# A change to a kernel

A Trainium2 kernel in Tile. Each change is traced through the code before it is run; then its result is given, and at the end why.

## The inputs

From the reference program:

~~~python
D_MODEL = 1024
BATCH = 1
SEQ = 256
DEPTH = 2
ROPE_THETA = 500000.0
NORM_EPS = 1e-6
Q_BLOCK = 128
MLA_HEADS = 8
MLA_NOPE_DIM = 64
MLA_ROPE_DIM = 32
MLA_QK_DIM = MLA_NOPE_DIM + MLA_ROPE_DIM
MLA_V_DIM = 64
MLA_Q_RANK = 384
MLA_KV_RANK = 256
CONV_CH = 512
CONV_WIDTH = 31
NSA_HEADS = 8
NSA_KV_GROUPS = 2
NSA_HEAD_DIM = 64
NSA_ROPE_DIM = NSA_HEAD_DIM // 4
NSA_N_BRANCH = 3
CMP_BLOCK = 32
CMP_STRIDE = 16
CMP_HIDDEN = 128
SLC_BLOCK = 64
SLC_TOP_N = 16
WINDOW = 512
NSA_Q_BLOCK = 64
FORCED_BLOCK_SCORE = 1e6
N_MIXERS = 3
D_FF = 4 * D_MODEL
IN_SPLITS = (
    MLA_Q_RANK,
    MLA_KV_RANK,
    MLA_ROPE_DIM,
    2 * CONV_CH,
    NSA_HEADS * NSA_HEAD_DIM,
    2 * NSA_N_BRANCH * NSA_KV_GROUPS * NSA_HEAD_DIM,
    NSA_N_BRANCH * NSA_HEADS,
    N_MIXERS * D_MODEL,
)
D_IN = sum(IN_SPLITS)
SPLIT_IDX = tuple(int(v) for v in np.cumsum(IN_SPLITS)[:-1])
kernel_name = "hybrid_mla_conformer_nsa_block"
~~~

The reference program's inputs, by name, type and shape:

~~~text
x: float32 [1, 256, 1024]
g_mix: float32 [2, 1024]
w_in: float32 [2, 1024, 6072]
g_cq: float32 [2, 384]
g_ckv: float32 [2, 256]
w_uq: float32 [2, 384, 768]
w_ukv: float32 [2, 256, 1024]
g_q_mla: float32 [2, 96]
g_k_mla: float32 [2, 96]
w_o_mla: float32 [2, 512, 1024]
b_glu: float32 [2, 1024]
w_dw: float32 [2, 31, 512]
b_dw: float32 [2, 512]
g_conv_ln: float32 [2, 512]
b_conv_ln: float32 [2, 512]
w_conv_out: float32 [2, 512, 1024]
b_conv_out: float32 [2, 1024]
pe_cmp_k: float32 [2, 32, 64]
pe_cmp_v: float32 [2, 32, 64]
w_cmp_k1: float32 [2, 2048, 128]
w_cmp_k2: float32 [2, 128, 64]
w_cmp_v1: float32 [2, 2048, 128]
w_cmp_v2: float32 [2, 128, 64]
g_q_nsa: float32 [2, 64]
g_k_nsa: float32 [2, 64]
w_o_nsa: float32 [2, 512, 1024]
w_out: float32 [2, 1024, 1024]
g_ffn: float32 [2, 1024]
w_ff1: float32 [2, 1024, 4096]
w_ff2: float32 [2, 4096, 1024]
~~~

## The kernel

This version passes the check below. Parts that the changes do not touch are left out, as marked.

~~~python
from contextlib import ExitStack
import numpy as np
import concourse.bass as bass
import concourse.tile as tile
from concourse import mybir
from concourse._compat import with_exitstack
F32 = mybir.dt.float32
R32 = mybir.dt.float32r
BF16 = mybir.dt.bfloat16
I32 = mybir.dt.int32
AF = mybir.ActivationFunctionType
ALU = mybir.AluOpType
AX = mybir.AxisListType
P = 128
D = 1024
T = 256
NB = T // P
DEPTH = 2
EPS = 1e-6
H = 8
QK = 96
RM = 32
RN = 16
DH = 64
# ... lines 25 to 31 stand in the diff
_o = 0
for _n, _w in _COLS:
    COL[_n] = (_o, _w)
    _o += _w
NCOL = _o
# ... lines 37 to 42 left out
NROW = _o
_CST = [("ident", 128), ("cmask", 128), ("cosm", 64), ("sinm", 64), ("cosn", 32), ("sinn", 32),
# ... lines 45 to 50 left out
NCST = _o
# ... lines 52 to 56 left out
def trunk_kernel(ctx: ExitStack, tc: tile.TileContext, A, out, depth=DEPTH, dbg=None):
    nc = tc.nc
    cp = ctx.enter_context(tc.tile_pool(name="cp", bufs=1))
    lp = ctx.enter_context(tc.tile_pool(name="lp", bufs=2))
    wp = ctx.enter_context(tc.tile_pool(name="wp", bufs=3))
    ap_ = ctx.enter_context(tc.tile_pool(name="ap", bufs=1))
# ... lines 63 to 69 stand in the diff
    PA = 6
    RB = 5
    S1 = 6
    WB = 5
    mm = nc.tensor.matmul
    act = nc.scalar.activation
# ... lines 76 to 94 stand in the diff
    nc.gpsimd.memset(onesm, 1.0 / 512)
    cosm = C("cosm").rearrange("p (b r) -> p b r", b=NB)
    sinm = C("sinm").rearrange("p (b r) -> p b r", b=NB)
    cosn = C("cosn").rearrange("p (b r) -> p b r", b=NB)
    sinn = C("sinn").rearrange("p (b r) -> p b r", b=NB)
    cmpm = C("cmpm").rearrange("p (b c) -> p b c", b=NB)
    def raw(src, n):
        r = wp.tile([P, 1024], F32, tag="raw", name="raw", bufs=RB)[:, :n]
        nc.sync.dma_start(out=r, in_=src)
        return r
    def piece(src, k, ring=0, half=0):
        n = src.shape[-1]
        r = raw(src, n)
        if ring == 0:
            hi = wp.tile([P, 1024], R32, tag="hi", name="hi", bufs=WB)[:, :n]
            lo = wp.tile([P, 1024], R32, tag="lo", name="lo", bufs=WB)[:, :n]
        else:
            if half == 0:
                ring2[0] = (ap_.tile([P, 2048], R32, tag="big", name="hi2", bufs=4),
                            ap_.tile([P, 2048], R32, tag="big", name="lo2", bufs=4))
            hi, lo = (t[:, half * 1024:half * 1024 + n] for t in ring2[0])
        act(hi, r, AF.Copy)
        tt(out=lo, in0=r, in1=hi.bitcast(F32), op=ALU.subtract)
# ... lines 118 to 125 left out
    def gemm_a(ps, ah, al, wh, wl, ks, first=True, last=True):
        n = len(ks)
        for i, (kw, ka) in enumerate(ks):
            mm(ps, lhsT=ah(ka), rhs=wh(kw), start=(first and i == 0), stop=False)
            mm(ps, lhsT=ah(ka), rhs=wl(kw), start=False, stop=False)
            mm(ps, lhsT=al(ka), rhs=wh(kw), start=False, stop=(last and i == n - 1))
    def split(hi, lo, src, tmp_shape=None):
        act(hi, src, AF.Copy)
        tt(out=lo, in0=src, in1=hi.bitcast(F32), op=ALU.subtract)
    def rsqrt(v, p, n, name):
        s = stat(n, name + "_s", I32)
        y = stat(n, name + "_y")
        h = stat(n, name + "_h")
        t = stat(n, name + "_t")
        s, y, h, t = s[:p], y[:p], h[:p], t[:p]
        ts(out=s, in0=v.bitcast(I32), scalar1=1, scalar2=None, op0=ALU.logical_shift_right)
        ts(out=h, in0=v, scalar1=-0.5, scalar2=None, op0=ALU.mult)
        ts(out=y.bitcast(I32), in0=s, scalar1=-1, scalar2=0x5f3759df, op0=ALU.mult, op1=ALU.add)
        for _ in range(3):
            if n == 1:
                ts(out=t, in0=y, scalar1=y, scalar2=h, op0=ALU.mult, op1=ALU.mult)
                ts(out=y, in0=t, scalar1=1.5, scalar2=y, op0=ALU.add, op1=ALU.mult)
            else:
                tt(out=t, in0=y, in1=y, op=ALU.mult)
# ... lines 150 to 171 stand in the diff
        for i in range(2):
            act(q, x[:, b, i * 512:(i + 1) * 512], AF.Square, accum_out=s[:, i:i + 1])
        v = stat(1, name + "_v")
        tt(out=v, in0=s[:, 0:1], in1=s[:, 1:2], op=ALU.add)
        ts(out=v, in0=v, scalar1=1.0 / D, scalar2=EPS, op0=ALU.mult, op1=ALU.add)
        return v
    def bc(ap, shape):
        return ap.broadcast_to(shape)
    def rope(X, n, half, ct, st, name, eng=None):
# ... lines 181 to 183 left out
        a = sp.tile([P, n, r], F32, tag="ra%d" % (n * r), name=name + "_ra", bufs=2)[:p]
        c = sp.tile([P, n, r], F32, tag="rb%d" % (n * r), name=name + "_rb", bufs=2)[:p]
        ctb = bc(ct.rearrange("p (o r) -> p o r", o=1), [p, n, r])
        stb = bc(st.rearrange("p (o r) -> p o r", o=1), [p, n, r])
        eng.tensor_tensor(out=a, in0=X[:, :, 0:r], in1=ctb, op=ALU.mult)
        eng.tensor_tensor(out=c[:, :, 0:half], in0=X[:, :, half:r], in1=stb[:, :, 0:half], op=ALU.mult)
        eng.tensor_tensor(out=c[:, :, half:r], in0=X[:, :, 0:half], in1=stb[:, :, half:r], op=ALU.mult)
        eng.tensor_tensor(out=X[:, :, 0:r], in0=a, in1=c, op=ALU.add)
# ... lines 192 to 200 stand in the diff
        def Rw(n):
            o, w = ROW[n]
            return rows[:, o:o + w]
        def s2(shape, name, dt=F32):
            return sp.tile(shape, dt, tag="s2", bufs=S2, name=name)
        def s1(name):
            return sp.tile([P, T], F32, tag="s1", bufs=S1, name=name)
        def pa(name, dt=F32):
            return sp.tile([P, 512], dt, tag="pa", bufs=PA, name=name)
# ... lines 210 to 215 stand in the diff
            for b in range(nb):
                nc.gpsimd.tensor_tensor(out=ct[:, b], in0=cs[:, b], in1=g, op=ALU.mult)
                nc.gpsimd.tensor_tensor(out=st[:, b], in0=sn[:, b], in1=gs, op=ALU.mult)
            return ct, st
        tq_m = table(cosm, sinm, Rw("qm"), Rw("qms"), NB, RM, "tqm")
        tk_m = table(cosm, sinm, Rw("km"), Rw("kms"), NB, RM, "tkm")
        tq_n = table(cosn, sinn, Rw("qn"), Rw("qns"), NB, RN, "tqn")
        tk_n = table(cosn, sinn, Rw("kn"), Rw("kns"), NB, RN, "tkn")
        tk_c = table(C("cosc").rearrange("p (b r) -> p b r", b=1), C("sinc").rearrange("p (b r) -> p b r", b=1),
                     Rw("kn"), Rw("kns"), 1, RN, "tkc")
        hv = lp.tile([P, 18], F32, tag="hv", name="hv", bufs=1)
# ... lines 227 to 237 stand in the diff
            for kp in range(4):
                wh, wl = piece(A["wA%d" % i][l, kp], 2)
                for b in range(NB):
                    gemm_a(ps[b][:, :n], hA(hh, b), hA(hl, b), lambda k: wh[:, k, :], lambda k: wl[:, k, :],
# ... lines 242 to 244 left out
        def take(n):
            ps = psum("mm", "psB")
            res = []
            for m in range(n):
                i = bpos[0]
                bpos[0] += 1
                wh, wl = piece(A["wB"][l, i], 8)
                o = ps[:, m * T:(m + 1) * T]
                gemm_b(o, lambda k: wh[:, k, :], lambda k: wl[:, k, :], hB(hh), hB(hl), [(k, k) for k in range(8)])
                res.append((B_TILES[i], o))
            return res, ps
        kr = ap_.tile([P, NB, 32], F32, tag="kr", name="kr")
        sg = ap_.tile([P, NB, 24], F32, tag="sg", name="sg")
        kcv = [s2([P, 4, 2, DH], "kcv") for _ in range(NB)]
# ... lines 259 to 263 left out
        ts(out=sg, in0=sg, scalar1=0.5, scalar2=0.5, op0=ALU.mult, op1=ALU.add)
        vsw = ap_.tile([P, NB, 2, P], F32, tag="vsw", name="vsw")
# ... lines 266 to 268 left out
        for b in range(NB):
            pv = psA[b].rearrange("p (z v d) -> p z v d", z=2, v=2)
# ... lines 271 to 284 left out
        ts(out=nv, in0=nst.rearrange("p b n -> p (b n)"), scalar1=1.0 / DH, scalar2=EPS, op0=ALU.mult, op1=ALU.add)
        nr = rsqrt(nv, P, 24, "nr").rearrange("p (b n) -> p b n", b=NB)
        qTn = ap_.tile([P, 4, T], F32, tag="qTn", name="qTn")
        kTn = ap_.tile([P, 2, T], F32, tag="kTn", name="kTn")
        for b in range(NB):
            tt(out=qn[b], in0=qn[b], in1=bc(col(nr[:, b, 0:8]), [P, 8, DH]), op=ALU.mult)
            tt(out=ksw[:, b], in0=ksw[:, b], in1=bc(col(nr[:, b, 8:12]), [P, 4, DH]), op=ALU.mult)
            rope(qn[b], 8, RN // 2, tq_n[0][:, b], tq_n[1][:, b], "rqn")
            rope(ksw[:, b], 4, RN // 2, tk_n[0][:, b], tk_n[1][:, b], "rkn")
            pt = psum("at", "qTn_p")
            for j in range(4):
                nc.tensor.transpose(pt[:, j * P:(j + 1) * P], qn[b][:, 2 * j:2 * j + 2].rearrange("p g d -> p (g d)"), ident)
            act(qTn[:, :, b * P:(b + 1) * P], pt.rearrange("p (j t) -> p j t", j=4), AF.Copy, scale=hv[:, 17:18])
            pt = psum("at", "kTn_p")
            for z in range(2):
                nc.tensor.transpose(pt[:, z * P:(z + 1) * P], ksw[:, b, 2 * z:2 * z + 2].rearrange("p g d -> p (g d)"), ident)
            ts(out=kTn[:, :, b * P:(b + 1) * P], in0=pt[:, :2 * P].rearrange("p (z t) -> p z t", z=2),
               scalar1=K("nk"), scalar2=None, op0=ALU.mult)
        kbd = ap_.tile([P, 32], F32, tag="kbd", name="kbd")
        vbd = ap_.tile([P, 2, DH], F32, tag="vbd", name="vbd")
        PcT = ap_.tile([P, T], F32, tag="PcT", name="PcT")
# ... lines 306 to 312 stand in the diff
                act(KD[0:64, :, b * P:(b + 1) * P], ptv[0:64], AF.Copy)
                if b == 0:
                    act(KD[64:128, :, 0:P - 1], ptv[64:128, :, 1:P], AF.Copy)
                else:
                    act(KD[64:128, :, b * P - 1:(b + 1) * P - 1], ptv[64:128], AF.Copy)
            nc.gpsimd.memset(kbd, 0.0)
            for xi, (wn, pe, w2) in enumerate((("ck1", "pek", "ck2"), ("cv1", "pev", "cv2"))):
                G = s2([P, 16, 2, 16], "G")
                nc.gpsimd.memset(G.rearrange("p a g c -> p (a g c)"), 0.0)
                for ph in range(2):
                    src = KD[:, 2 * xi:2 * xi + 2, 16 * ph:16 * ph + 240].rearrange("p g (c a u) -> p a g c u", a=8, u=2)
                    for g in range(2):
# ... lines 325 to 331 stand in the diff
                th = stat(32, "cmpt")
# ... lines 333 to 339 stand in the diff
                    kx = kx2[:, 0]
                    kq = sp.tile([P, DH], F32, tag="kq", name="kq", bufs=1)[:32]
                    cs = stat(1, "css")
                    act(kx, p2[:32, :DH], AF.Copy, scale=0.5)
                    act(kq, p2[:32, :DH], AF.Square, scale=0.5, accum_out=cs[:32])
                    cv_ = stat(1, "csv")
                    ts(out=cv_[:32], in0=cs[:32], scalar1=1.0 / DH, scalar2=EPS, op0=ALU.mult, op1=ALU.add)
                    cr = rsqrt(cv_[:32], 32, 1, "cr")
# ... lines 348 to 354 stand in the diff
                        ts(out=kbd[sl, 16 * g:16 * g + 16], in0=p3[sl, 16 * g:16 * g + 16], scalar1=K("nk")[sl],
                           scalar2=None, op0=ALU.mult)
                else:
                    s4 = stat(128, "cmps4")
                    nc.vector.tensor_copy(s4.rearrange("p (r c) -> p r c", r=4),
                                          bc(s.rearrange("p (o c) -> p o c", o=1), [P, 4, 32]))
                    mm(p2[:, :DH], lhsT=s4, rhs=K(w2), start=True, stop=True)
# ... lines 362 to 368 stand in the diff
                    mm(pS[:, o:o + 32], lhsT=qTn[:, j, b * P:(b + 1) * P], rhs=kbd, start=True, stop=True)
            Pc = sp.tile([P, NB, 8, 16], F32, tag="Pc", name="Pc", bufs=1)
            tt(out=Pc, in0=pS[:, :256].rearrange("p (b n c) -> p b n c", b=NB, c=16),
               in1=bc(cmpm.rearrange("p b (o c) -> p b o c", o=1), [P, NB, 8, 16]), op=ALU.add)
            Pcf = Pc.rearrange("p b n c -> p (b n) c")
            cmx = stat(16, "cmx")
            nc.vector.tensor_reduce(out=cmx, in_=Pcf, axis=AX.X, op=ALU.max)
            ts(out=cmx, in0=cmx, scalar1=NEG * 0.1, scalar2=None, op0=ALU.max)
            tt(out=Pcf, in0=Pcf, in1=bc(col(cmx), [P, 16, 16]), op=ALU.subtract)
            act(Pcf, Pcf, AF.Exp)
            csm = stat(16, "csm")
            nc.vector.tensor_reduce(out=csm, in_=Pcf, axis=AX.X, op=ALU.add)
            ts(out=csm, in0=csm, scalar1=1e-30, scalar2=None, op0=ALU.max)
            crc = stat(16, "crc")
            nc.vector.reciprocal(crc, csm)
            sgv = sg.rearrange("p b (g j n) -> p b j g n", g=2, n=3)
            for b in range(NB):
# ... lines 386 to 464 stand in the diff
            ch, cl = (lambda i: cq[:, i] if i < 3 else ckv[:, i - 3]), (lambda i: cq[:, 3 + i] if i < 3 else ckv[:, i - 1])
            sqs = []
            for n in (1, 2, 2):
                res, _ = take(n)
                for (nm, i), o in res:
                    g = K("gcq", i) if nm == "cq" else K("gckv", i)
                    idx = len(sqs)
                    act(ch(idx), o, AF.Copy, scale=g)
                    stt(out=cl(idx), in0=o, scalar=g, in1=ch(idx).bitcast(F32), op0=ALU.mult, op1=ALU.subtract)
                    sq = s1("csq")
# ... lines 475 to 481 stand in the diff
                        mm(pss[:, o + b:o + b + 1], lhsT=sqs[i][:, b * P:(b + 1) * P], rhs=ones[:, 0:1],
                           start=(i == i0), stop=(i == i1 - 1))
            ts(out=cms[:, 0:2], in0=pss[:, 0:2], scalar1=EPS / 384, scalar2=EPS * EPS, op0=ALU.mult, op1=ALU.add)
            ts(out=cms[:, 2:4], in0=pss[:, 2:4], scalar1=1.0 / 256, scalar2=EPS, op0=ALU.mult, op1=ALU.add)
            rkv = rsqrt(cms[:, 2:4], P, 2, "rkv")
            return ch, cl, cms, rkv
        cA = lambda f, b: (lambda k: f(k)[:, b * P:(b + 1) * P])
        def mla_prep(ch, cl, cms, rkv):
            krs = stat(2, "krs")
            krr = ap_.tile([P, NB, 32], F32, tag="krr", name="krr")
            for b in range(NB):
                kq2 = stat(32, "krq")
                act(kq2, kr[:, b, :], AF.Square, accum_out=krs[:, b:b + 1])
                nc.gpsimd.tensor_copy(krr[:, b, :], kr[:, b, :])
                rope(krr[:, b:b + 1, :], 1, RM // 2, tk_m[0][:, b], tk_m[1][:, b], "rkr", nc.gpsimd)
# ... lines 497 to 503 stand in the diff
                dv = dst[:QK, 4 * i:4 * i + 4, b * P:(b + 1) * P]
                if on_act:
                    act(dv, ptv[:QK], AF.Copy, scale=vec[:QK])
                else:
                    ts(out=dv, in0=ptv[:QK], scalar1=vec[:QK], scalar2=None, op0=ALU.mult)
            wq = [piece(A["uq"][l, k], 1) for k in range(3)]
            for b in range(NB):
                mst = stat(8, "mst")
                xq = []
                for i in range(2):
                    ps = psum("mm", "uq")
                    gemm_a(ps[:, :384], cA(ch, b), cA(cl, b), lambda k: wq[k][0][:, 0, 384 * i:384 * i + 384],
                           lambda k: wq[k][1][:, 0, 384 * i:384 * i + 384], [(k, k) for k in range(3)])
                    sq = s2([P, 4, QK], "msq")
                    act(sq.rearrange("p h d -> p (h d)"), ps[:, :384], AF.Square)
                    xq.append(s2([P, 4, QK], "xq"))
                    act(xq[i].rearrange("p h d -> p (h d)"), ps[:, :384], AF.Copy)
                    nc.vector.tensor_reduce(out=mst[:, 4 * i:4 * i + 4], in_=sq, axis=AX.X, op=ALU.add)
                mv = stat(8, "mv")
                ts(out=mv, in0=mst, scalar1=1.0 / QK, scalar2=cms[:, b:b + 1], op0=ALU.mult, op1=ALU.add)
# ... lines 524 to 529 left out
            for b in range(NB):
# ... lines 531 to 546 left out
                for i in range(2):
                    rk = col(mr[:, 4 * i:4 * i + 4])
                    xk = s2([P, 4, QK], "xk")
                    tt(out=xk[:, :, RM:], in0=kn[:, 4 * i:4 * i + 4], in1=bc(rk, [P, 4, DH]), op=ALU.mult)
                    tt(out=xk[:, :, :RM], in0=bc(krr[:, b:b + 1, :], [P, 4, RM]), in1=bc(rk, [P, 4, RM]), op=ALU.mult)
                    heads_T(xk, i, b, kTm, K("vk"), True)
        def glu():
            upad = sp.tile([P, 4, T + 30], F32, tag="cv", name="upad", bufs=2)
            nc.gpsimd.memset(upad[:, :, 0:30], 0.0)
            for i in range(4):
# ... lines 557 to 560 left out
                stt(out=upad[:, i, 30:], in0=g_, scalar=1.0, in1=a_, op0=ALU.add, op1=ALU.mult)
            return upad
        def taps(ca, upad, k0, k1):
            for k in range(k0, k1):
                for i in range(4):
                    if k == 0:
                        ts(out=ca[:, i], in0=upad[:, i, 0:T], scalar1=K("wdw", 31 * i), scalar2=K("bdw", i),
                           op0=ALU.mult, op1=ALU.add)
                    else:
# ... lines 570 to 590 stand in the diff
                mm(prb[:, b * P:(b + 1) * P], lhsT=ones, rhs=dg, start=True, stop=True)
            yh = ap_.tile([P, 8, T], R32, tag="big", name="yh", bufs=4)
            yl = ap_.tile([P, 8, T], R32, tag="big", name="yl", bufs=4)
            for i in range(4):
                tt(out=ca[:, i], in0=ca[:, i], in1=prb[:, :T], op=ALU.mult)
# ... lines 596 to 598 left out
                stt(out=ca[:, i], in0=ct, scalar=1.0, in1=ca[:, i], op0=ALU.add, op1=ALU.mult)
                split(yh[:, i], yl[:, i], ca[:, i])
            return yh, yl
        gt = {}
        def gates(n):
            for _ in range(n):
                i = B_TILES[bpos[0]][1]
                if i % 8 == 0:
                    gt[i // 8] = ap_.tile([P, 8, T], F32, tag="big", name="gt", bufs=4)
                res, ps = take(2)
                act(gt[i // 8][:, i % 8:i % 8 + 2], ps.rearrange("p (m t) -> p m t", m=2), AF.Tanh, scale=0.5)
        upad = glu()
        ca = sp.tile([P, 4, T], F32, tag="cv", name="ca", bufs=2)
        lr = low_rank()
        compress_kv()
        oh = ap_.tile([P, 8, T], R32, tag="hh", name="oh", bufs=2)
# ... lines 615 to 638 stand in the diff
                if gi != 1:
                    gsl = gt[gi][:, c:c + 2].rearrange("p c t -> p (c t)")
                else:
                    res, ps = take(2)
                    assert res[0][0][1] == 8 + c
                    gsl = s2([P, 512], "gb")
                    act(gsl, ps, AF.Tanh, scale=0.5)
                wh, wl = piece(A[wn][l, c2], 4)
                ps = psum("mm", "wo")
                for u in range(2):
                    gemm_b(ps[:, u * T:(u + 1) * T], lambda k: wh[:, k, u * P:(u + 1) * P],
                           lambda k: wl[:, k, u * P:(u + 1) * P], hB(th_), hB(tl_), [(k, k + ko) for k in range(4)])
# ... lines 651 to 670 stand in the diff
        for b in range(NB):
            acc_pass(po4, held, mh, ml, 8, b)
            for n in range(2):
                xs = x[:, b, n * 512:(n + 1) * 512]
                stt(out=xs, in0=po4[b][n], scalar=0.5, in1=xs, op0=ALU.mult, op1=ALU.add)
            transposed(x[:, b], b, K("gffn"), h2, l2, "n2t")
        r2 = []
        for b in range(NB):
            v = sumsq_row(b, "n2")
# ... lines 680 to 686 stand in the diff
            ps = psum("mm", "ff1")
            for u in range(2):
                wh, wl = piece(A["ff1"][l, 2 * gi + u], 8)
                gemm_b(ps[:, u * T:(u + 1) * T], lambda k: wh[:, k, :], lambda k: wl[:, k, :], hB(h2), hB(l2),
                       [(k, k) for k in range(8)])
            r = s2([P, 512], "r")
            act(r, ps, AF.Relu)
            rhf, rlf = pa("rh", R32), pa("rl", R32)
            act(rhf, r, AF.Square)
            stt(out=r, in0=ps, scalar=0.0, in1=r, op0=ALU.max, op1=ALU.mult)
            tt(out=rlf, in0=r, in1=rhf.bitcast(F32), op=ALU.subtract)
# ... lines 698 to 700 left out
        for gi in range(NG):
            if gi + 1 < NG:
                rs.append(ff1(gi + 1))
            held.append([(2 * gi + u, u) + piece(A["ff2"][l, 2 * gi + u], 1, ring=1, half=u) for u in range(2)])
            if gi < NG - tail:
# ... lines 706 to 717 left out
def _lay(w, k, n):
    L, K_, N_ = w.shape
    return np.ascontiguousarray(w.reshape(L, k, P, N_ // n, n).transpose(0, 3, 2, 1, 4)).reshape(L, N_ // n, P, k * n)
def _rowsplit(w, k):
    L, K_, N_ = w.shape
    return np.ascontiguousarray(w.reshape(L, K_ // (P * k), k, P, N_).transpose(0, 1, 3, 2, 4)).reshape(L, K_ // (P * k), P, k * N_)
def _consts():
    f = np.float32
    c = np.zeros((P, NCST), f)
    def put(n, a):
        o, w = CST[n]
        c[:, o:o + w] = np.asarray(a, f).reshape(P, w)
    put("ident", np.eye(P))
    i = np.arange(P)
    put("cmask", np.where(i[None, :] > i[:, None], f(NEG), f(0)))
    def rot(pos, rot_dim):
        half = rot_dim // 2
        inv = np.power(f(500000.0), -np.arange(half, dtype=f) * f(2.0 / rot_dim)).astype(f)
        ang = pos.astype(f)[..., None] * inv
        cs, sn = np.cos(ang).astype(f), np.sin(ang).astype(f)
        return np.concatenate([cs, cs], -1), np.concatenate([-sn, sn], -1)
    pos = i[:, None] + P * np.arange(NB)[None, :]
    a, b = rot(pos, 32)
    put("cosm", a)
    put("sinm", b)
    a, b = rot(pos, 16)
    put("cosn", a)
    put("sinn", b)
    a, b = rot((i % 16) * 16 + 31, 16)
    put("cosc", a)
    put("sinc", b)
    cc = np.arange(16)
    ok = ((cc * 16 + 31)[None, None, :] <= pos[:, :, None]) & (cc < NCMP)[None, None, :]
    put("cmpm", np.where(ok, f(0), f(NEG)))
    put("bdm", np.where(((i % 32) // 16)[:, None] == np.arange(2)[None, :], f(0.5), f(0)))
    return c
def _arrays(inp):
    f = {k: np.asarray(v) for k, v in inp.items()}
    L = DEPTH
    one = np.float32(1)
# ... lines 758 to 764 stand in the diff
    off = {"cq": o_cq, "ckv": o_ckv, "ua": o_u, "ug": o_u + 512, "gt": o_gm}
    wb = np.concatenate([w[:, :, off[n] + P * i:off[n] + P * (i + 1)] for n, i in B_TILES], -1)
    a["wB"] = _lay(wb, 8, P)
    a["uq"] = _rowsplit(f["w_uq"], 1)
    ukv = f["w_ukv"].reshape(L, 256, H, 2, DH).transpose(0, 1, 3, 2, 4).reshape(L, 256, 1024)
    a["ukv"] = _rowsplit(ukv, 1)
    a["ck1"], a["cv1"] = (_rowsplit(f[n], 8) for n in ("w_cmp_k1", "w_cmp_v1"))
    a["wo_mla"], a["wconv"] = (_lay(f[n], 4, 256) for n in ("w_o_mla", "w_conv_out"))
    won = f["w_o_nsa"].reshape(L, 2, 4, DH, D).transpose(0, 2, 1, 3, 4).reshape(L, 512, D)
    a["wo_nsa"] = _lay(np.ascontiguousarray(won), 4, 256)
    a["w_out"] = _rowsplit(f["w_out"], 1)
    a["ff1"] = _lay(f["w_ff1"], 8, 128)
    a["ff2"] = _rowsplit(f["w_ff2"], 1)
    cols = np.zeros((L, P, NCOL), np.float32)
    def put(n, v):
        o, wd = COL[n]
# ... lines 781 to 787 stand in the diff
    for n, src in (("vq", "g_q_mla"), ("vk", "g_k_mla")):
        v = np.ones((L, P), np.float32)
        v[:, RM:QK] = f[src][:, RM:]
        put(n, v[:, :, None])
    for n, src in (("nq", "g_q_nsa"), ("nk", "g_k_nsa")):
        v = np.ones((L, 2, DH), np.float32)
        v[:, :, RN:] = f[src][:, None, RN:]
        put(n, v.reshape(L, P, 1))
    for n, src in (("pek", "pe_cmp_k"), ("pev", "pe_cmp_v")):
        put(n, f[src].reshape(L, 16, P).transpose(0, 2, 1))
    put("ck2", f["w_cmp_k2"])
    put("cv2", f["w_cmp_v2"])
    a["cols"] = cols
    rows = np.zeros((L, NROW), np.float32)
    for n, src, r in (("qm", "g_q_mla", RM), ("km", "g_k_mla", RM), ("qn", "g_q_nsa", RN), ("kn", "g_k_nsa", RN)):
        g = f[src][:, :r]
        o, wd = ROW[n]
        rows[:, o:o + wd] = g
        o, wd = ROW[n + "s"]
        rows[:, o:o + wd] = np.concatenate([g[:, r // 2:], g[:, :r // 2]], -1)
# ... lines 808 to 823 left out
~~~

## The check

Each version is built for the chip and then run in the instruction-level simulator with its race detector on. The run must end, and the outputs must be finite and agree with the reference within bounds. A version can fail by a data race, a semaphore race, a deadlock, NaN or inf, wrong values, a read of memory that it has not written, or a refusal by the build. The simulator fills memory that was never written with NaN and refuses most reads of bytes that still belong to an earlier tile. Tile gives a tile its slot at its first write; tiles of one tag take their slots in the order in which the code first writes them, while other ready work may be reordered; a deadlock over slots is found when the kernel is built.

## Change 1, to the kernel above

~~~diff
--- before.py
+++ after.py
@@ -25,7 +25,7 @@
 FF = 4096
 NCMP = 15
 NEG = -1e30
-_COLS = [("gmix", 8), ("gffn", 8), ("gcq", 3), ("gckv", 2), ("bglu", 8), ("wdw", 124), ("bdw", 4),
+_COLS = [("gffn", 8), ("gcq", 3), ("gckv", 2), ("bglu", 8), ("wdw", 124), ("bdw", 4),
          ("gln", 4), ("bln", 4), ("bco", 8), ("vq", 1), ("vk", 1), ("nq", 1), ("nk", 1),
          ("pek", 16), ("pev", 16), ("ck2", 64), ("cv2", 64)]
 COL = {}
@@ -63,7 +63,7 @@
     sp = ctx.enter_context(tc.tile_pool(name="sp", bufs=2))
     pp = ctx.enter_context(tc.tile_pool(name="pp", bufs=1, space=bass.MemoryType.PSUM))
     def psum(tag, name):
-        return pp.tile([P, 512], F32, tag=tag, name=name, bufs={"mm": 2, "at": 4, "po": 1, "ch": 1}[tag])
+        return pp.tile([P, 512], F32, tag=tag, name=name, bufs={"mm": 2, "at": 3, "pt": 2, "po": 1}[tag])
     def stat(n, name, dt=F32):
         return sp.tile([P, n], dt, tag="st%d" % n, name=name, bufs=2 if n > 64 else 6)
     S2 = 6
@@ -76,19 +76,17 @@
     tt = nc.vector.tensor_tensor
     ts = nc.vector.tensor_scalar
     stt = nc.vector.scalar_tensor_tensor
+    cst = cp.tile([P, NCST], F32, name="cst")
+    ident = cst[:, 0:P]
     x = cp.tile([P, NB, D], F32, name="x")
-    for b in range(NB):
-        nc.sync.dma_start(out=x[:, b, :], in_=A["x"][b * P:(b + 1) * P, :])
-    cst = cp.tile([P, NCST], F32, name="cst")
-    nc.sync.dma_start(out=cst, in_=A["cst"])
+    nc.sync.dma_start(out=x[:, 0, :], in_=A["x"][0:P, :])
+    nc.sync.dma_start(out=ident, in_=A["ident"])
+    nc.sync.dma_start(out=x[:, 1, :], in_=A["x"][P:2 * P, :])
     def C(n):
         o, w = CST[n]
         return cst[:, o:o + w]
-    ident = C("ident")
     identb = cp.tile([P, P], BF16, name="identb")
     maskb = cp.tile([P, P], BF16, name="maskb")
-    nc.gpsimd.tensor_copy(identb, ident)
-    nc.gpsimd.tensor_copy(maskb, C("cmask"))
     ones = cp.tile([P, P], F32, name="ones")
     nc.gpsimd.memset(ones, 1.0)
     onesm = cp.tile([P, P], F32, name="onesm")
@@ -150,22 +148,27 @@
                 tt(out=t, in0=t, in1=h, op=ALU.mult)
                 stt(out=y, in0=t, scalar=1.5, in1=y, op0=ALU.add, op1=ALU.mult)
         return y
-    def transposed(src, b, g, hh, hl, name, r=None):
+    def transposed(src, b, g, hh, hl, name):
         for c0 in range(0, 8, 4):
             pt = psum("at", name)
-            sv = src[:, c0 * P:(c0 + 4) * P]
-            if r is not None:
-                xn = sp.tile([P, 512], F32, tag="s2", bufs=S2, name=name + "x")
-                ts(out=xn, in0=sv, scalar1=r, scalar2=None, op0=ALU.mult)
-                sv = xn
-            for c in range(4):
-                nc.tensor.transpose(pt[:, c * P:(c + 1) * P], sv[:, c * P:(c + 1) * P], ident)
+            for c in range(c0, c0 + 4):
+                nc.tensor.transpose(pt[:, (c - c0) * P:(c - c0 + 1) * P], src[:, c * P:(c + 1) * P], ident)
             for c in range(c0, c0 + 4):
                 pc = pt[:, (c - c0) * P:(c - c0 + 1) * P]
                 hc = hh[:, c, b * P:(b + 1) * P]
                 act(hc, pc, AF.Copy, scale=g[:, c:c + 1])
                 stt(out=hl[:, c, b * P:(b + 1) * P], in0=pc, scalar=g[:, c:c + 1], in1=hc.bitcast(F32),
                     op0=ALU.mult, op1=ALU.subtract)
+    def normed(src, b, r, grow, hh, hl, name):
+        for c0 in range(0, 8, 4):
+            sl = slice(c0 * P, (c0 + 4) * P)
+            xn = sp.tile([P, 512], F32, tag="s2", bufs=S2, name=name + "x")
+            stt(out=xn, in0=src[:, sl], scalar=r, in1=grow[:, sl], op0=ALU.mult, op1=ALU.mult)
+            pt = psum("at", name)
+            for c in range(4):
+                nc.tensor.transpose(pt[:, c * P:(c + 1) * P], xn[:, c * P:(c + 1) * P], ident)
+            split(hh[:, c0:c0 + 4, b * P:(b + 1) * P], hl[:, c0:c0 + 4, b * P:(b + 1) * P],
+                  pt.rearrange("p (c t) -> p c t", c=4))
     def sumsq_row(b, name):
         q = sp.tile([P, D // 2], F32, tag="s2", bufs=S2, name=name + "_q")
         s = stat(2, name + "_ss")
@@ -192,9 +195,7 @@
     def layer(l):
         last_layer = l == depth - 1
         cols = lp.tile([P, NCOL], F32, tag="cols", name="cols")
-        nc.sync.dma_start(out=cols, in_=A["cols"][l])
         rows = lp.tile([P, NROW], F32, tag="rows", name="rows", bufs=1)
-        nc.sync.dma_start(out=rows, in_=A["rows"][l])
         def K(n, i=None):
             o, w = COL[n]
             return cols[:, o:o + w] if i is None else cols[:, o + i:o + i + 1]
@@ -210,6 +211,18 @@
         hB = lambda t: (lambda k: t[:, k, :])
         hA = lambda t, b: (lambda k: t[:, k, b * P:(b + 1) * P])
         col = lambda ap: ap.rearrange("p (n o) -> p n o", o=1)
+        hh = ap_.tile([P, 8, T], R32, tag="hh", name="hh", bufs=2)
+        hl = ap_.tile([P, 8, T], R32, tag="hl", name="hl", bufs=2)
+        grow = raw(bass.AP(tensor=A["gmix"].tensor, offset=A["gmix"].offset + l * D, ap=[[0, P], [1, D]]), D)
+        for b in range(NB):
+            r = rsqrt(sumsq_row(b, "n1"), P, 1, "n1")
+            normed(x[:, b], b, r, grow, hh, hl, "n1t")
+        if l == 0:
+            nc.sync.dma_start(out=cst[:, P:], in_=A["cst"][:, P:])
+            nc.gpsimd.tensor_copy(identb, ident)
+            nc.gpsimd.tensor_copy(maskb, C("cmask"))
+        nc.sync.dma_start(out=cols, in_=A["cols"][l])
+        nc.sync.dma_start(out=rows, in_=A["rows"][l])
         def table(cs, sn, g, gs, nb, r, name):
             ct = lp.tile([P, nb, r], F32, tag=name + "c", name=name + "c", bufs=1)
             st = lp.tile([P, nb, r], F32, tag=name + "s", name=name + "s", bufs=1)
@@ -227,11 +240,6 @@
         for o, n, src, f in ((0, 8, "bglu", 0.5), (8, 4, "gln", 0.5), (12, 4, "bln", 0.5),
                              (16, 1, "vq", float(QK) ** -0.5), (17, 1, "nq", float(DH) ** -0.5)):
             nc.gpsimd.tensor_scalar(out=hv[:, o:o + n], in0=K(src), scalar1=f, scalar2=None, op0=ALU.mult)
-        hh = ap_.tile([P, 8, T], R32, tag="hh", name="hh", bufs=2)
-        hl = ap_.tile([P, 8, T], R32, tag="hl", name="hl", bufs=2)
-        for b in range(NB):
-            r = rsqrt(sumsq_row(b, "n1"), P, 1, "n1")
-            transposed(x[:, b], b, K("gmix"), hh, hl, "n1t", r)
         def part_a(i, name):
             n = A_COLS[i]
             ps = [psum("at", name) for _ in range(NB)]
@@ -306,7 +314,7 @@
         def compress_kv():
             KD = ap_.tile([P, 4, T], F32, tag="big", name="KD", bufs=4)
             for b in range(NB):
-                pt = psum("ch", "KD_p")
+                pt = psum("pt", "KD_p")
                 ptv = pt.rearrange("p (x t) -> p x t", x=4)
                 for xg in range(4):
                     nc.tensor.transpose(ptv[:, xg], kcv[b][:, xg].rearrange("p o d -> p (o d)"), ident)
@@ -325,7 +333,7 @@
                         tt(out=G[:, 8 * ph:8 * ph + 8, g, 0:NCMP], in0=src[:, :, g, :, 0],
                            in1=bc(col(K(pe)[:, 8 * ph:8 * ph + 8]), [P, 8, NCMP]), op=ALU.add)
                 w1 = [raw(A[wn][l, i], 1024).rearrange("p (k n) -> p k n", k=8) for i in range(2)]
-                ph_ = psum("ch", "cmp1")
+                ph_ = psum("pt", "cmp1")
                 for k in range(16):
                     mm(ph_[:, :32], lhsT=w1[k // 8][:, k % 8, :], rhs=G[:, k].rearrange("p g c -> p (g c)"),
                        start=(k == 0), stop=(k == 15))
@@ -333,7 +341,7 @@
                 act(th, ph_[:, :32], AF.Tanh, scale=0.5)
                 s = stat(32, "cmps")
                 stt(out=s, in0=th, scalar=1.0, in1=ph_[:, :32], op0=ALU.add, op1=ALU.mult)
-                p2 = psum("ch", "cmp2")
+                p2 = psum("pt", "cmp2")
                 if xi == 0:
                     mm(p2[:32, :DH], lhsT=s, rhs=K(w2), start=True, stop=True)
                     kx2 = sp.tile([P, 2, DH], F32, tag="kx", name="kx", bufs=1)[:32]
@@ -348,7 +356,7 @@
                     ts(out=kx, in0=kx, scalar1=cr, scalar2=None, op0=ALU.mult)
                     rope(kx.rearrange("p (o d) -> p o d", o=1), 1, RN // 2, tk_c[0][:32, 0], tk_c[1][:32, 0], "rkc")
                     nc.vector.tensor_copy(kx2[:, 1], kx)
-                    p3 = psum("ch", "cmp3")
+                    p3 = psum("pt", "cmp3")
                     nc.tensor.transpose(p3[:, :32], kx2.rearrange("p o d -> p (o d)"), ident[:32, :32])
                     for g in range(2):
                         sl = slice(64 * g, 64 * g + 64)
@@ -362,7 +370,7 @@
                     tt(out=vbd, in0=bc(p2[:, :DH].rearrange("p (o d) -> p o d", o=1), [P, 2, DH]),
                        in1=bc(col(C("bdm")), [P, 2, DH]), op=ALU.mult)
         def compress_scores():
-            pS = psum("ch", "cS")
+            pS = psum("pt", "cS")
             for b in range(NB):
                 for j in range(4):
                     o = b * 128 + j * 32
@@ -386,79 +394,90 @@
                 cv = crc[:, b * 8:(b + 1) * 8].rearrange("p (j g) -> p j g", j=4)
                 tt(out=cv, in0=cv, in1=sgv[:, b, :, :, 0], op=ALU.mult)
             tt(out=Pcf, in0=Pcf, in1=bc(col(crc), [P, 16, 16]), op=ALU.mult)
-            pt = psum("ch", "PcT_p")
+            pt = psum("pt", "PcT_p")
             for b in range(NB):
                 nc.tensor.transpose(pt[:, b * P:(b + 1) * P], Pc[:, b].rearrange("p n c -> p (n c)"), ident)
             act(PcT, pt[:, :T], AF.Copy)
         oh = ol = None
-        def softmax_unit(pS, b, nz, gate, name):
-            nk = P * (b + 1)
-            n = nz * nk
-            pv = pS[:, :n].rearrange("p (z k) -> p z k", z=nz)
-            nm = stat(nz, name + "m")
+        def softmax_unit(pS, n, gate, name):
+            pv = pS.rearrange("p (z k) -> p z k", z=n)
+            nm = stat(n, name + "m")
             nc.vector.tensor_reduce(out=nm, in_=pv, axis=AX.X, op=ALU.max, negate=True)
             Pt = pa(name + "P")
-            Pv = Pt[:, :n].rearrange("p (z k) -> p z k", z=nz)
-            sm = stat(nz, name + "s")
-            for z in range(nz):
+            Pv = Pt.rearrange("p (z k) -> p z k", z=n)
+            sm = stat(n, name + "s")
+            for z in range(n):
                 act(Pv[:, z], pv[:, z], AF.Exp, bias=nm[:, z:z + 1], accum_out=sm[:, z:z + 1])
-            rc = stat(nz, name + "r")
+            rc = stat(n, name + "r")
             nc.vector.reciprocal(rc, sm)
             if gate is not None:
-                tt(out=rc, in0=rc, in1=gate, op=ALU.mult)
-            for z in range(nz):
-                if z == 0:
+                rv = rc.rearrange("p (h z) -> p h z", z=2)
+                tt(out=rv, in0=rv, in1=gate, op=ALU.mult)
+            unit[0] += 1
+            if unit[0] % 2:
+                tt(out=Pv, in0=Pv, in1=bc(col(rc), [P, n, 512 // n]), op=ALU.mult)
+            else:
+                for z in range(n):
                     act(Pv[:, z], Pv[:, z], AF.Copy, scale=rc[:, z:z + 1])
-                else:
-                    ts(out=Pv[:, z], in0=Pv[:, z], scalar1=rc[:, z:z + 1], scalar2=None, op0=ALU.mult)
-            pt = psum("at", name + "T")
-            for i in range(nz * (b + 1)):
+            pt = psum("pt", name + "T")
+            for i in range(4):
                 nc.tensor.transpose(pt[:, i * P:(i + 1) * P], Pt[:, i * P:(i + 1) * P], ident)
             PT = pa(name + "PT")
-            act(PT[:, :n], pt[:, :n], AF.Copy)
+            act(PT, pt, AF.Copy)
             return PT
-        def nsa_attention(j, o):
+        unit = [0]
+        sgh = sg.rearrange("p b (h n) -> p b h n", n=3)
+        def nsa_attention(jp, o):
             po = psum("po", "nO")
-            for b in range(NB):
+            for b, js in ((0, (0, 1)), (1, (0,)), (1, (1,))):
                 nk = P * (b + 1)
-                pSs = [psum("at", "nS") for g in range(2)]
-                pvs = [pS[:, :2 * nk].rearrange("p (z k) -> p z k", z=2) for pS in pSs]
+                nj = len(js)
+                PTs = []
                 for g in range(2):
                     gs = slice(64 * g, 64 * g + 64)
-                    mm(pvs[g], lhsT=qTn[gs, j, b * P:(b + 1) * P], rhs=kTn[gs, :, 0:nk], start=True, stop=False)
-                for g in range(2):
-                    mm(pvs[g][:, :, b * P:nk], lhsT=identb, rhs=bc(maskb.rearrange("p (o k) -> p o k", o=1), [P, 2, P]),
-                       start=False, stop=True)
-                PTs = [softmax_unit(pSs[g], b, 2, sg[:, b, 3 * (g * 4 + j) + 1:3 * (g * 4 + j) + 3], "n") for g in range(2)]
-                for z in range(2):
+                    pS = psum("at", "nS")
+                    pv = pS.rearrange("p (h z k) -> p h z k", h=nj, z=2)
+                    for i, j in enumerate(js):
+                        mm(pv[:, i], lhsT=qTn[gs, 2 * jp + j, b * P:(b + 1) * P], rhs=kTn[gs, :, 0:nk], start=True, stop=False)
+                        mm(pv[:, i, :, b * P:nk], lhsT=identb, rhs=bc(maskb.rearrange("p (o k) -> p o k", o=1), [P, 2, P]),
+                           start=False, stop=True)
+                    h0 = g * 4 + 2 * jp + js[0]
+                    PTs.append(softmax_unit(pS, 2 * nj, sgh[:, b, h0:h0 + nj, 1:3], "n"))
+                for i, j in enumerate(js):
+                    for z in range(2):
+                        for kb in range(b + 1):
+                            u = (i * 2 + z) * (b + 1) + kb
+                            for g in range(2):
+                                gs = slice(64 * g, 64 * g + 64)
+                                c = j * T + b * P
+                                mm(po[gs, c:c + P], lhsT=vsw[:, kb, z, gs], rhs=PTs[g][:, u * P:(u + 1) * P],
+                                   start=(b == 0 and u == 0), stop=False)
+            for j in range(2):
+                r = slice(32 * (2 * jp + j), 32 * (2 * jp + j) + 32)
+                mm(po[:, j * T:(j + 1) * T], lhsT=vbd[r].rearrange("p g d -> p (g d)"), rhs=PcT[r, :],
+                   start=False, stop=(j == 1), tile_position=(r.start, 0))
+            split(o[0][:, 4 + 2 * jp:6 + 2 * jp], o[1][:, 4 + 2 * jp:6 + 2 * jp], po.rearrange("p (j t) -> p j t", j=2))
+        def mla_attention(jp, o):
+            po = psum("po", "mO")
+            for b, hs in ((0, (0, 1, 2, 3)), (1, (0, 1)), (1, (2, 3))):
+                nk = P * (b + 1)
+                pS = psum("at", "mS")
+                pv = pS.rearrange("p (h k) -> p h k", k=nk)
+                for i, hh_ in enumerate(hs):
+                    h = 4 * jp + hh_
+                    mm(pv[:, i], lhsT=qTm[:QK, h, b * P:(b + 1) * P], rhs=kTm[:QK, h, 0:nk], start=True, stop=False)
+                    mm(pv[:, i, b * P:nk], lhsT=identb, rhs=maskb, start=False, stop=True)
+                PT = softmax_unit(pS, len(hs), None, "m")
+                for i0 in range(0, len(hs), 2):
                     for kb in range(b + 1):
-                        i = z * (b + 1) + kb
-                        for g in range(2):
-                            gs = slice(64 * g, 64 * g + 64)
-                            mm(po[gs, b * P:(b + 1) * P], lhsT=vsw[:, kb, z, gs], rhs=PTs[g][:, i * P:(i + 1) * P],
-                               start=(b == 0 and i == 0), stop=False)
-            for b in range(NB):
-                mm(po[:, b * P:(b + 1) * P], lhsT=vbd[32 * j:32 * j + 32].rearrange("p g d -> p (g d)"),
-                   rhs=PcT[32 * j:32 * j + 32, b * P:(b + 1) * P], start=False, stop=(b == NB - 1), tile_position=(32 * j, 0))
-            split(o[0][:, 4 + j], o[1][:, 4 + j], po[:, :T])
-        def mla_attention(j, o):
-            po = psum("po", "mO")
-            for b in range(NB):
-                nk = P * (b + 1)
-                PTs = []
-                for g in range(2):
-                    h = 2 * j + g
-                    pS = psum("at", "mS")
-                    mm(pS[:, :nk], lhsT=qTm[:QK, h, b * P:(b + 1) * P], rhs=kTm[:QK, h, 0:nk], start=True, stop=False)
-                    mm(pS[:, b * P:nk], lhsT=identb, rhs=maskb, start=False, stop=True)
-                    PTs.append(softmax_unit(pS, b, 1, None, "m"))
-                for kb in range(b + 1):
-                    for g in range(2):
-                        h = 2 * j + g
-                        gs = slice(64 * g, 64 * g + 64)
-                        mm(po[gs, b * P:(b + 1) * P], lhsT=Vm[:, kb, h * DH:(h + 1) * DH], rhs=PTs[g][:, kb * P:(kb + 1) * P],
-                           start=(b == 0), stop=(b == 1 and kb == 1))
-            split(o[0][:, j], o[1][:, j], po[:, :T])
+                        for i in (i0, i0 + 1):
+                            h = 4 * jp + hs[i]
+                            gs = slice(64 * (h % 2), 64 * (h % 2) + 64)
+                            c = (hs[i] // 2) * T + b * P
+                            u = i * (b + 1) + kb
+                            mm(po[gs, c:c + P], lhsT=Vm[:, kb, h * DH:(h + 1) * DH], rhs=PT[:, u * P:(u + 1) * P],
+                               start=(b == 0 and i0 == 0), stop=(b == 1 and hs[i] >= 2 and kb == 1))
+            split(o[0][:, 2 * jp:2 * jp + 2], o[1][:, 2 * jp:2 * jp + 2], po.rearrange("p (j t) -> p j t", j=2))
         def low_rank():
             cq = ap_.tile([P, 8, T], R32, tag="big", name="cq", bufs=4)
             ckv = ap_.tile([P, 4, T], R32, tag="ckv", name="ckv")
@@ -475,7 +494,7 @@
                     act(sq, o, AF.Square)
                     sqs.append(sq)
             cms = sp.tile([P, 4], F32, tag="cms", name="cms", bufs=1)
-            pss = psum("ch", "css")
+            pss = psum("pt", "css")
             for i0, i1, o in ((0, 3, 0), (3, 5, 2)):
                 for b in range(NB):
                     for i in range(i0, i1):
@@ -497,7 +516,7 @@
             kse = stat(2, "kse")
             ts(out=kse, in0=krs, scalar1=1.0 / QK, scalar2=EPS, op0=ALU.mult, op1=ALU.add)
             def heads_T(xx, i, b, dst, vec, on_act):
-                pt = psum("ch", "mT")
+                pt = psum("pt", "mT")
                 ptv = pt.rearrange("p (h t) -> p h t", h=4)
                 for h in range(4):
                     nc.tensor.transpose(ptv[:QK, h], xx[:, h, :], ident)
@@ -570,21 +589,21 @@
                         stt(out=ca[:, i], in0=upad[:, i, k:k + T], scalar=K("wdw", 31 * i + k), in1=ca[:, i],
                             op0=ALU.mult, op1=ALU.add)
         def conv_norm(ca):
-            pm = psum("ch", "cmu")
+            pm = psum("pt", "cmu")
             for i in range(4):
                 mm(pm[:, :T], lhsT=onesm, rhs=ca[:, i], start=(i == 0), stop=(i == 3))
             csq = [s1("csq4") for _ in range(4)]
             for i in range(4):
                 tt(out=ca[:, i], in0=ca[:, i], in1=pm[:, :T], op=ALU.subtract)
                 act(csq[i], ca[:, i], AF.Square)
-            pvv = psum("ch", "cvar")
+            pvv = psum("pt", "cvar")
             for b in range(NB):
                 for i in range(4):
                     mm(pvv[:, b:b + 1], lhsT=csq[i][:, b * P:(b + 1) * P], rhs=onesm[:, 0:1], start=(i == 0), stop=(i == 3))
             cvv = stat(2, "cvv")
             ts(out=cvv, in0=pvv[:, 0:2], scalar1=EPS, scalar2=None, op0=ALU.add)
             crs = rsqrt(cvv, P, 2, "crs")
-            prb = psum("ch", "crb")
+            prb = psum("pt", "crb")
             for b in range(NB):
                 dg = sp.tile([P, P], F32, tag="dg", name="dg")
                 ts(out=dg, in0=ident, scalar1=crs[:, b:b + 1], scalar2=None, op0=ALU.mult)
@@ -615,24 +634,21 @@
         ol = ap_.tile([P, 8, T], R32, tag="hl", name="ol", bufs=2)
         compress_scores()
         nsa_attention(0, (oh, ol))
-        gates(2)
-        nsa_attention(1, (oh, ol))
-        gates(2)
+        gates(4)
         Vm = ap_.tile([P, NB, 512], F32, tag="Vm", name="Vm")
         qTm = ap_.tile([P, H, T], F32, tag="big", name="qTm", bufs=4)
         kTm = ap_.tile([P, H, T], F32, tag="big", name="kTm", bufs=4)
         mla_prep(*lr)
-        nsa_attention(2, (oh, ol))
-        nsa_attention(3, (oh, ol))
+        nsa_attention(1, (oh, ol))
         taps(ca, upad, 0, 15)
-        for j in range(4):
+        for j in range(2):
             mla_attention(j, (oh, ol))
         gates(4)
         taps(ca, upad, 15, 31)
         yh, yl = conv_norm(ca)
         mh = ap_.tile([P, 8, T], R32, tag="hh", name="mh", bufs=2)
         ml = ap_.tile([P, 8, T], R32, tag="hl", name="ml", bufs=2)
-        for wn, th_, tl_, ko, gi in (("wo_nsa", oh, ol, 4, 2), ("wo_mla", oh, ol, 0, 0), ("wconv", yh, yl, 0, 1)):
+        for wn, th_, tl_, ko, gi in (("wo_nsa", oh, ol, 4, 2), ("wconv", yh, yl, 0, 1), ("wo_mla", oh, ol, 0, 0)):
             for c2 in range(4):
                 c = 2 * c2
                 g2 = gt[2][:, c:c + 2].rearrange("p c t -> p (c t)")
@@ -651,20 +667,20 @@
                 if gi != 1:
                     stt(out=gsl, in0=gsl, scalar=1.0, in1=ps, op0=ALU.add, op1=ALU.mult)
                     if gi == 0:
-                        tt(out=g2, in0=g2, in1=gsl, op=ALU.add)
+                        tt(out=gsl, in0=g2, in1=gsl, op=ALU.add)
+                        split(mh[:, c:c + 2].rearrange("p c t -> p (c t)"), ml[:, c:c + 2].rearrange("p c t -> p (c t)"), gsl)
                 else:
                     ob = s2([P, 512], "ob")
                     for u in range(2):
                         act(ob[:, u * T:(u + 1) * T], ps[:, u * T:(u + 1) * T], AF.Identity, bias=K("bco", c + u))
                     stt(out=gsl, in0=gsl, scalar=1.0, in1=ob, op0=ALU.add, op1=ALU.mult)
-                    tt(out=gsl, in0=g2, in1=gsl, op=ALU.add)
-                    split(mh[:, c:c + 2].rearrange("p c t -> p (c t)"), ml[:, c:c + 2].rearrange("p c t -> p (c t)"), gsl)
+                    tt(out=g2, in0=g2, in1=gsl, op=ALU.add)
         def acc_pass(po4, held, ah, al, nk, b):
             for kw, ka, wh, wl in held:
                 for n in range(2):
                     gemm_a(po4[b][n], hA(ah, b), hA(al, b), lambda k: wh[:, 0, n * 512:(n + 1) * 512],
                            lambda k: wl[:, 0, n * 512:(n + 1) * 512], [(0, ka)], first=(kw == 0), last=(kw == nk - 1))
-        po4 = [[psum("at", "wo0"), psum("at", "wo1")], [psum("po", "wo2"), psum("ch", "wo3")]]
+        po4 = [[psum("at", "wo0"), psum("at", "wo1")], [psum("po", "wo2"), psum("pt", "wo3")]]
         held = [(k, k) + piece(A["w_out"][l, k], 1, ring=k // 4, half=k % 2) for k in range(8)]
         h2 = ap_.tile([P, 8, T], R32, tag="hh", name="h2", bufs=2)
         l2 = ap_.tile([P, 8, T], R32, tag="hl", name="l2", bufs=2)
@@ -680,7 +696,7 @@
             rv = stat(1, "rv")
             nc.vector.reciprocal(rv, v)
             r2.append(rv)
-        po4 = [[psum("at", "f0"), psum("at", "f1")], [psum("po", "f2"), psum("ch", "f3")]]
+        po4 = [[psum("at", "f0"), psum("at", "f1")], [psum("po", "f2"), psum("pt", "f3")]]
         NG = 16
         tail = 2
         def ff1(gi):
@@ -758,7 +774,7 @@
     w = f["w_in"]
     o_cq, o_ckv, o_kr, o_u, o_q, o_kv, o_g, o_gm = 0, 384, 640, 672, 1696, 2208, 2976, 3000
     kv = w[:, :, o_kv:o_kv + 768].reshape(L, D, 6, 128)
-    a = {"x": f["x"].reshape(T, D), "cst": _consts()}
+    a = {"x": f["x"].reshape(T, D), "cst": _consts(), "gmix": f["g_mix"], "ident": np.eye(P, dtype=np.float32)}
     w0 = np.concatenate([w[:, :, o_kr:o_kr + 32], w[:, :, o_g:o_g + 24], kv[:, :, 0], kv[:, :, 1]], -1)
     w1 = np.concatenate([kv[:, :, j] for j in (2, 3, 4, 5)], -1)
     a["wA0"], a["wA1"], a["wA2"] = (_rowsplit(v, 2) for v in (w0, w1, w[:, :, o_q:o_q + 512]))
@@ -781,7 +797,7 @@
         cols[:, :, o:o + wd] = v
     def per(v):
         return v.reshape(L, -1, P).transpose(0, 2, 1)
-    for n, src in (("gmix", "g_mix"), ("gffn", "g_ffn"), ("gcq", "g_cq"), ("gckv", "g_ckv"), ("bglu", "b_glu"),
+    for n, src in (("gffn", "g_ffn"), ("gcq", "g_cq"), ("gckv", "g_ckv"), ("bglu", "b_glu"),
                    ("bdw", "b_dw"), ("gln", "g_conv_ln"), ("bln", "b_conv_ln"), ("bco", "b_conv_out")):
         put(n, per(f[src]))
     put("wdw", f["w_dw"].reshape(L, 31, 4, P).transpose(0, 3, 2, 1).reshape(L, P, 124))
~~~

### Trace

1. Hunks in order.
- `_COLS`: `gmix` leaves `cols`; offsets shift through `COL`.
- `psum`: tags become mm 2, at 3, pt 2, po 1.
- Prologue: `ident` becomes `cst[:, 0:P]` with its own DMA; the other constants move into layer 0.
- `transposed` loses `r`; new `normed` uses s2, at, hh, hl.
- `layer`: the `cols` and `rows` DMAs move below the first norm; `grow` is a broadcast load into tag raw.
- All `ch` tiles are renamed `pt`.
- `softmax_unit`, `nsa_attention` and `mla_attention` are regrouped into full 512-column units, with `po` holding two head pairs.
- Call order: two attention calls each; output loop order nsa, conv, mla; `split(mh, ml)` moves to gi 0.
- Both `po4` lists: at, at, po, pt.
- Host: `gmix` and `ident` arrays are added.

2. PSUM total: 2+3+2+1 = 8 banks, which equals the 8 available.

3. Moved reads. `ident` is first in `_CST`, so `cst[:, 0:P]` is loaded by its DMA before `normed`. `cst[:, P:]`, `identb` and `maskb` are written under `l == 0`, ahead of `table` and of attention. `normed` reads no `K(...)`, and the `cols` DMA precedes `hv`. `grow` has source pattern `[[0, P], [1, D]]`; the Trainium skill, "DMA: Bandwidth & Descriptors", permits a repeating source. `raw` takes n = 1024, the tile's full width. In `normed`, x·r·g is transposed and split over `[P, 4, 128]` views, the same product as before with g along the free axis. Whether `A` exposes `.tensor` and `.offset` for the new arrays depends on left-out lines.

4. NSA scores, b = 0, js = (0, 1): `pv` is h=2, z=2, k=128. Does the `start=True` of i = 1 damage i = 0? The Trainium skill, "PSUM — Partial Sum Buffer", states that a first matmul clears the bits of the bank and quadrants written, not data, and that matmuls complete in program order. The mask matmul of i = 0 is issued before the i = 1 start, so i = 0 is finished data by then. For b = 1, k = 256 and the mask lands on columns 128:256 of each z. The gate `sgh[:, b, h0:h0+nj, 1:3]` has shape `[P, nj, 2]`, matching `rv`; h0 = 4g+2jp+js[0] agrees with the old index 3(4g+j)+1.

5. NSA `po`. Unit b = 0: u = 0 starts each half `gs` (64 partitions, separate quadrants), columns 0:128; u = 1 adds. For i = 1, c = 256: u = 2 finds clear bits and overwrites, u = 3 adds. Unit (1,(0,)): c = 128, u = 0..3 as z·2+kb, first overwrites, the rest add. Unit (1,(1,)): c = 384, the same. The `vbd` matmuls add over 0:256 and 256:512 with row positions 0, 32 (jp 0) and 64, 96 (jp 1).

These two writes come from different row tiles into one bank. The same PSUM page warns that two such writes collide unless software synchronises them. Before the change, the two final matmuls of a call both used `tile_position=(32 * j, 0)`, one row tile. Now `for j in range(2)` issues tile (0,0) and then tile (32,0) back to back, both K = 32, both writing all 128 partitions of the single `po` bank, 256 fp32 columns each.

6. Does anything order these two matmuls? They write disjoint columns of one tile, so no data dependency joins them. Tile gives two TensorE instructions queue order only, which is stated as insufficient across row tiles, and the safe form is a separate PSUM tile per row tile. The Trainium skill, "TensorE: Matmul & The Clock Gate", gives matmuls in distinct row groups as starting within about 4 ns of each other. Both read `vbd` and `PcT`, ready since `compress_scores`, so no wait falls between them. The conflict stands on every call of `nsa_attention`. The score matmuls with K = 64 at row 0 and row 64 write different `at` tiles, so that pair is closed by `pS = psum("at", "nS")` inside the g loop.

7. MLA `po`. b = 0, i0 = 0: heads 0 and 1 start partitions 0:64 and 64:128 at c = 0. i0 = 2: c = 256, clear bits, overwrite. Unit (1,(0,1)): c = 128, u = 2i+kb; (1,(2,3)): c = 384. All have K = 128, so no row tiling arises. Column block hs//2 maps to pair 2jp+hs//2 in `oh`, as before.

8. Slots in attention. `pa` has 6: an NSA unit pair holds Pt, PT, Pt, PT; each Pt frees after its transposes, so at most 3 or 4 are needed. `stat(2)` and `stat(4)` use nm, sm, rc, three of 6 per unit. Are long-lived st2 tiles caught? `rkv` is an st2 tile, written in `low_rank` and read in `mla_prep`. In `nsa_attention(0)` the b = 1 units allocate 4×3 st2 tiles with one slot held by `rkv`; the previous code allocated st2 in that same window for every unit, and a free slot among the other five serves each new tile, since Tile allocates from the free pool.

9. Slots in the tail. `po4` takes two `at` slots of three. b = 0: `acc_pass` fills both, `stt` frees them, and `transposed` takes `at` twice with slots free. In the FF phase `ff1` uses `mm` only in the printed lines; the last-trip code is left out. `part_a` takes two `at` tiles, inside 3.

10. Output loop. gi 2 writes gt[2] in place; gi 1 adds into `g2`; gi 0 forms g2+gsl in gt[0] and splits. The sum is unchanged. `take(2)` for tiles 8+c needs no gate order change, since `gates(4)` twice consume the same 16 tiles before the loop. Tag big: gt[2], gt[0], yh, yl are live, 4 of 4, with the same allocation order: gt[0] now lives to gi 0, and the next big tiles (`hi2`, `lo2`) are written after it.

11. Weighing. Indices, written-bits and slot counts close. The open fault is step 5 and 6: two row-tile matmuls into the `po` bank with only queue order between them, met in the first `nsa_attention(0, ...)` of layer 0. Against it, the older code issued a K = 128 matmul next to a K = 32 matmul in the same bank and passed, but that pair shares array rows, whereas rows 0:32 and 32:64 are disjoint tiles. The forecast is a PSUM bank conflict reported as a data race, or refused earlier if the builder checks it.

Verdict before the run: it fails with a data race (chance of passing: 30 in 100).

### Result

The version failed with a data race.

~~~text
PsumBankConflict: PSUM bank conflict (core 0): PE WRITE(nO_1148) and the earlier PE WRITE(nO_1148) both use PSUM bank 7, partitions 0-31, and nothing orders them: the earlier instruction is PE instruction #889 and engine PE is only synchronized with PE instructions through #877. PSUM collision: two Tensor Engine matmuls from different row tiles (stationary operands at SBUF partitions 0 and 32, tiling mode 32x128) write the same PSUM bank quadrant (partitions 0-127 and 0-127) without ordering. The PE array runs different row tiles of one tiling mode concurrently; on trn2 this is NRT error 1004 (PSUM_COLLISION) at 4 or more fp32 columns per matmul and silently wrong sums at 1-2 columns.
Prior Instruction I-1306 :  PE Matmult out=[dt.float32@nO_1148_set:[[512, 128], [1, 256]]] in=[dt.float32@PcT_528_set:[[256, 32], [1, 256]], dt.float32@vbd_527_set:[[128, 32], [1, 128]]] start_tensor_calc=False stop_tensor_calc=False tile_size=(32, 128) tile_position=(0, 0) 
Current Instruction I-1307 :  PE Matmult out=[dt.float32@nO_1148_set+256:[[512, 128], [1, 256]]] in=[dt.float32@PcT_528_set+8192:[[256, 32], [1, 256]], dt.float32@vbd_527_set+4096:[[128, 32], [1, 128]]] start_tensor_calc=False stop_tensor_calc=True tile_size=(32, 128) tile_position=(32, 0)  update:S[PE_49]+=10
~~~

## Trying a fix

Steps 5 and 6 found this. I-1306 and I-1307 are the `vbd` matmuls for j = 0 and 1 of `nsa_attention(0, ...)`, with stationary operands at partitions 0 and 32. Both write `nO_1148` in bank 7. A repair can order them; evacuating half 0 between them supplies semaphore waits without another tile.

~~~diff
--- before.py
+++ after.py
@@ -456,6 +456,6 @@
                 r = slice(32 * (2 * jp + j), 32 * (2 * jp + j) + 32)
                 mm(po[:, j * T:(j + 1) * T], lhsT=vbd[r].rearrange("p g d -> p (g d)"), rhs=PcT[r, :],
-                   start=False, stop=(j == 1), tile_position=(r.start, 0))
-            split(o[0][:, 4 + 2 * jp:6 + 2 * jp], o[1][:, 4 + 2 * jp:6 + 2 * jp], po.rearrange("p (j t) -> p j t", j=2))
+                   start=False, stop=True, tile_position=(r.start, 0))
+                split(o[0][:, 4 + 2 * jp + j], o[1][:, 4 + 2 * jp + j], po[:, j * T:(j + 1) * T])
         def mla_attention(jp, o):
             po = psum("po", "mO")
~~~

The first `split` reads columns 0:256 after matmul 0; Tile serialises different engines on one bank, so matmul 1 waits for those reads. Columns 0:256 are already complete, and columns 256:512 keep their written bits. No slot or space is added. The remaining risks are a simulator objection to reading the bank between matmuls, or a later fault hidden behind this early one, since the build alone has passed. The ordering chain makes success likely. Chance of passing: 84 in 100.

The patched version stopped with an error in the simulator.

~~~text
RuntimeError: I-1309: start=False matmul into nO_1148 outside an open accumulation group in that PSUM bank (none started, already stopped, or the data belongs to another group): missing start=True?
~~~

### A second try, on top of the first

The first try's cause was right and the bank conflict is no longer reported, but its patch fell short. With `stop=True` the j = 0 `vbd` matmul closes the group in the `nO_1148` bank; I-1309, likely the j = 1 matmul, then adds with `start=False` outside an open group. A `start=True` there would discard the sums already in columns 256:512. Leaving the group open instead would rest on an early read of it. A repair must keep one group and use no two row tiles. Padding the stationary operand supplies that: a 128-row tile holds `vbd[r]` in rows r and zero elsewhere, so both matmuls contract all of `PcT` on the full array. An `s2` tile carries both padded blocks, without added SBUF, and the single stop and single `split` return.

~~~diff
--- before.py
+++ after.py
@@ -453,9 +453,12 @@
                                 mm(po[gs, c:c + P], lhsT=vsw[:, kb, z, gs], rhs=PTs[g][:, u * P:(u + 1) * P],
                                    start=(b == 0 and u == 0), stop=False)
+            vm = s2([P, 2, P], "vm")
+            nc.gpsimd.memset(vm.rearrange("p j d -> p (j d)"), 0.0)
             for j in range(2):
                 r = slice(32 * (2 * jp + j), 32 * (2 * jp + j) + 32)
-                mm(po[:, j * T:(j + 1) * T], lhsT=vbd[r].rearrange("p g d -> p (g d)"), rhs=PcT[r, :],
-                   start=False, stop=True, tile_position=(r.start, 0))
-                split(o[0][:, 4 + 2 * jp + j], o[1][:, 4 + 2 * jp + j], po[:, j * T:(j + 1) * T])
+                nc.vector.tensor_copy(vm[r, j], vbd[r].rearrange("p g d -> p (g d)"))
+            for j in range(2):
+                mm(po[:, j * T:(j + 1) * T], lhsT=vm[:, j], rhs=PcT, start=False, stop=(j == 1))
+            split(o[0][:, 4 + 2 * jp:6 + 2 * jp], o[1][:, 4 + 2 * jp:6 + 2 * jp], po.rearrange("p (j t) -> p j t", j=2))
         def mla_attention(jp, o):
             po = psum("po", "mO")
~~~

Every matmul into the NSA `po` bank now has 128 contraction rows, so queue order suffices, and the group stops once. All rows of `PcT` are written and finite, so the zero rows add nothing. The new risk is one more `s2` tile per call among six slots; it lives only until the two matmuls and depends on no later `s2` tile. A fault elsewhere in the regrouped attention could still show, but its printed indices agree. Chance of passing: 86 in 100.

The patched version passed the check.

The pass confirms that the padded matmuls clear the bank conflict, keep one accumulation group and fit the `s2` slots; the patched version was not run on a chip. The patch cures the fault, since no 32-row tile is left in `po`, and the regrouping stays. It gives up the two 32-row matmuls for 128-row ones, and adds a memset, two copies and an `s2` tile per call. The second try said that a repair must keep one group and use no two row tiles; that is too strict, since a separate PSUM tile for one of the two matmuls, or a real wait between them, would meet the rule as well. The printed lines show no other place to mend.

## Why change 1 failed

Two TensorE writes from different row tiles of one tiling mode may not meet unordered in one bank quadrant, and queue order does not order them. The rule is in the message and in the Trainium skill, "PSUM — Partial Sum Buffer", which measures error 1004 from 4 fp32 columns; these matmuls write 256, so a chip would be harmed too. Before the change, both closing matmuls of a call used `tile_position=(32 * j, 0)`, one row tile.

The trace in hindsight. Steps 5 and 6 decided it and hold, and the result settles step 11's doubt: the build accepted the kernel and the run reported the conflict. Step 3 (`.tensor` and `.offset` of `A`) and step 9 (last FF trips) rested on left-out lines; the patched version passed with both. Step 11's reason why a K = 128 and a K = 32 neighbour are safe was a guess; the message limits the conflict to one tiling mode. The trace named no second fault. The error of the first try came from that try's own `stop=True`, not from the change. It is the simulator's rule on open groups: on trn2 the mark of a group's last matmul has no observable effect, so this error does not show that the first try's ordering was wrong.

To carry over. When a change merges heads into one PSUM tile, list the `tile_position` rows of the small-K matmuls that now write that bank. Two different row tiles of one tiling mode that write the same bank quadrant need separate PSUM tiles, or a wait or an explicit drain between them, because queue order and disjoint columns do not protect them. Padding the stationary operand with zeros to the full 128 rows removes the row tiles instead, provided that the whole moving operand is written and finite.
